# A change to a kernel

A Trainium2 kernel in Tile. Each change is traced through the code before it is run; then its result is given, and at the end why.

## The inputs

From the reference program:

~~~python
D_MODEL = 1024
BATCH = 1
SEQ = 256
DEPTH = 2
N_A = DEPTH // 2
N_B = DEPTH - N_A
MEM_LEN = 256
MEM_HEADS = 4
MEM_HEAD_DIM = D_MODEL // 8
MEM_WIDTH = MEM_HEADS * MEM_HEAD_DIM
CONV_DIM = D_MODEL
CONV_WIDTH = 3
FOX_HEADS = 8
FOX_HEAD_DIM = D_MODEL // FOX_HEADS
FOX_WIDTH = FOX_HEADS * FOX_HEAD_DIM
D_FF = ((8 * D_MODEL // 3 + 255) // 256) * 256
Q_BLOCK = 128
RMS_EPS = 1e-6
NEG_INF = float(np.finfo(np.float32).min)
DEPTH_2 = 1
N_DIFF_HEADS = 4
DIFF_HEAD_DIM = 64
DIFF_WIDTH = N_DIFF_HEADS * 2 * DIFF_HEAD_DIM
N_MLA_HEADS = 4
MLA_NOPE_DIM = 128
MLA_ROPE_DIM = 64
MLA_QK_DIM = MLA_NOPE_DIM + MLA_ROPE_DIM
MLA_V_DIM = 128
MLA_Q_RANK = 384
MLA_KV_RANK = 256
MLA_WIDTH = N_MLA_HEADS * MLA_V_DIM
MIX_WIDTH = DIFF_WIDTH + MLA_WIDTH
IN_WIDTH = 3 * DIFF_WIDTH + MLA_Q_RANK + MLA_KV_RANK + MLA_ROPE_DIM
IN_SPLITS = [DIFF_WIDTH, 2 * DIFF_WIDTH, 3 * DIFF_WIDTH,
             3 * DIFF_WIDTH + MLA_Q_RANK, 3 * DIFF_WIDTH + MLA_Q_RANK + MLA_KV_RANK]
def setup_inputs(seed=0):
    out = dict(first_inputs(seed))
    for name, value in second_inputs(seed + 1).items():
        if name != "x":
            out[name + "_2"] = value
    for name, value in third_inputs(seed + 2).items():
        if name != "x":
            out[name + "_3"] = value
    return out
def setup_inputs(seed=0):
    import zlib
    import numpy as np
    out = dict(_drawn_inputs(seed))
    spreads = {}
    factors = {'mem_norm': 7.947,
     'kv_norm': 4.986,
     'g_q_lat_2': 3.062,
     'rel_bias_3': 2.693,
     'norm_mix_w_3': 5.851,
     'norm_ffn_w_3': 12.444,
     'a_log_3': 3.061,
     'dt_bias_3': 8.0,
     'gdn_norm_w_3': 8.0,
     'q_norm_w_3': 8.0,
     'k_norm_w_3': 8.0,
     'router_b_3': 37.893,
     'b1_3': 23.916,
     'b2_3': 64.0}
    for name, (base, spread) in spreads.items():
        noise = np.random.default_rng([zlib.crc32(name.encode()), seed]).standard_normal(out[name].shape)
        drawn = base * np.exp(spread * noise) if base else spread * noise
        out[name] = __import__('jax').numpy.asarray(drawn.astype(out[name].dtype))
    for name, factor in factors.items():
        out[name] = (out[name] * factor).astype(out[name].dtype)
    return out
~~~

## The kernel

This version passes the check below. Parts that the changes do not touch are left out, as marked.

~~~python
import math
from contextlib import ExitStack, nullcontext
from itertools import chain
import numpy as np
import concourse.bacc as bacc
import concourse.bass as bass
import concourse.tile as tile
from concourse import mybir
from concourse.bass_utils import run_bass_kernel_spmd
F32 = mybir.dt.float32
F32R = mybir.dt.float32r
BF16 = mybir.dt.bfloat16
# ... lines 13 to 15 left out
PSUM = bass.MemoryType.PSUM
# ... lines 17 to 25 left out
BIGS = 4
SMALLS = 64
PARTS = 3
# ... lines 29 to 67 left out
def offsets(table):
    o, at = {}, 0
    for n, w in table:
        o[n] = (at, at + w)
        at += w
    return o, at
# ... lines 74 to 76 left out
def const_table():
# ... lines 78 to 91 left out
    for qb, at, n in ((0, 0, 128), (1, 128, 256)):
        r = qb * 128 + p[:, None] - np.arange(n)[None, :]
        rel[:, at:at + n] = np.where(r >= 0, -r, BIG)
# ... lines 95 to 141 left out
def const_moe():
# ... lines 143 to 153 left out
    put("base", np.where(np.arange(32) < BIGS, 128, SMALLS)[None, :])
# ... lines 155 to 163 left out
CONST2 = {n: CONST.pop(n) for n in ("rel", "cos", "sin", "rot")}
# ... lines 165 to 168 left out
def layouts(i):
# ... lines 170 to 238 left out
    for j, n in enumerate(("lambda_q1", "lambda_k1", "lambda_q2", "lambda_k2")):
# ... lines 240 to 266 left out
class Norm:
    urgent = warm = False
    tag = "aux"
    def __init__(s, net, x, weight=None, eps=D * EPS):
        s.net, s.x, s.weight, s.eps = net, x, weight, eps
    def sums(s, c):
# ... lines 273 to 276 left out
        n.nc.scalar.activation(q, s.x[:, c], AF.Square,
                               scale=1.0 if s.weight is None else s.weight[:, c:c + 1])
# ... lines 279 to 288 left out
class Gained(Norm):
    def __init__(s, net, x, gain, shift=None):
        super().__init__(net, x)
        s.gain, s.shift, s.urgent = gain, shift, shift is not None
        s.parts = [t[:, :, :T if shift is None else T + 2] for t in net.xparts()]
        if shift is not None:
            for i in range(2):
                hi, lo = (t[:, :, T + i] for t in s.parts)
                net.nc.vector.tensor_copy(hi, shift)
                net.nc.vector.tensor_sub(lo, shift, hi.bitcast(F32))
    def step(s, c):
        s.net.gain1(*s.parts, s.x, s.gain, c)
        s.sums(c)
class Modulated(Norm):
# ... lines 303 to 307 left out
    def step(s, c):
        s.sums(c)
        s.net.nc.scalar.activation(s.xa[:, c], s.x[:, c], AF.Copy, scale=s.a[:, c:c + 1])
    def finish(s):
        nc, xa = s.net.nc, s.xa
        for c in range(8):
            nc.vector.tensor_mul(xa[:, c], xa[:, c], s.rstd)
            nc.scalar.activation(xa[:, c], xa[:, c], AF.Identity, bias=s.shift[:, c:c + 1])
            if c % 2 == 0:
                s.net.busy(xa[:, c], "aux", 2)
# ... lines 318 to 332 left out
    def statistics(s, after=None):
# ... lines 334 to 346 left out
class Net:
    def __init__(s, nc, tc, ctx, I, O):
# ... lines 349 to 352 left out
        s.xp = E(tc.tile_pool(name="xp", bufs=1))
        s.hp = E(tc.tile_pool(name="hp", bufs=1))
        s.front = ctx.enter_context(ExitStack())
        s.ps = s.front.enter_context(tc.tile_pool(name="ps", bufs=1, space=PSUM))
# ... lines 357 to 374 left out
    def bank(s, name="mm", shape=(128, 512), tag="mm", bufs=3):
        return s.ps.tile(list(shape), F32, name=name, tag=tag, bufs=bufs)
    def acc(s):
        return [s.ps.tile([128, 2, 256], F32, name=f"acc{i}", tag=f"acc{i}") for i in range(4)]
# ... lines 379 to 400 left out
    def parted(s):
        return [s.hp.tile([128, 2 * UNIT], F32R, name=n, tag=n, bufs=PARTS) for n in ("whi", "wlo")]
    def split(s, hi, lo, x):
        a = s.nc.scalar.activation(hi, x, AF.Copy)
        s.nc.vector.tensor_sub(lo, x, hi.bitcast(F32))
        return a
    def mm3(s, out, w, x, first, last):
        mm = s.nc.tensor.matmul
        mm(out, w[0], x[0], start=first, stop=False, skip_group_check=True)
# ... lines 410 to 413 left out
    def gain1(s, hi, lo, x, g, c):
        h = hi[:, c, :T]
        s.nc.scalar.activation(h, x[:, c], AF.Copy, scale=g[:, c:c + 1])
# ... lines 417 to 423 left out
    def rstd(s, x, n, chunks, scale=1.0, lhs=None, name="rstd", tables=False):
        nc = s.nc
        p = s.bank("ssq", (128, 256), "aux", 1)
        for i, c in enumerate(chunks):
            q = s.sp.tile([128, T], F32, name="sq", tag="sq", bufs=2)
            sq = nc.scalar.activation(q, c, AF.Square)
            nc.tensor.matmul(p, (s.c("ones")[:, :128] if lhs is None else lhs), q, start=i == 0,
# ... lines 431 to 457 left out
    def tables(s, name, after=None):
        load = lambda: s.nc.scalar.preload_act_table_set(name)
        if after is None:
# ... lines 461 to 468 left out
    def ffn(s, nm, w, residual, start=None):
        nc = s.nc
        xg = nm.parts
        acc = s.acc()
        act = {}
        def up(j):
            if nm.shift is None:
                p = s.bank("gu")
                ps = [(p[:, i * T:(i + 1) * T], i == 0) for i in range(2)]
            else:
                ps = [(s.bank("gu", (128, T + 2)), True) for i in range(2)]
            if j == 0 and start is None:
                s.projs([next(w), next(w)], xg, ps)
            else:
                for i in range(2):
                    s.projs([next(w)], xg, ps[i:i + 1])
            if j == 0:
                if start is not None:
                    start()
                s.early = nm.exp
                s.tables(SILU, nm.exp)
            a = s.sp.tile([128, T], F32, name="fa", tag="A")
            (g, _), (u, _) = ps
            b = s.sp.tile([128, T], F32, name="fb", tag="B")
            nc.vector.tensor_mul(a, g[:, :T], nm.rstd)
            if nm.shift is None:
# ... lines 495 to 508 left out
        def down(j):
            d = next(w)
            for c in range(8):
                cs = slice(c * 128, c * 128 + 128)
                s.mm3(acc[c // 2][:, c % 2], (d[0][:, cs], d[1][:, cs]), act[j],
                      j == 0 and c % 2 == 0, j == NF - 1)
        for j in range(NF + 1):
            if j < NF:
                up(j)
            if j:
                down(j - 1)
            next(s.side, None)
        for c in range(8):
            residual(c, acc[c // 2][:, c % 2])
# ... lines 523 to 532 left out
        def f(c, p):
            s.nc.vector.scalar_tensor_tensor(xn[:, c], p, 0.5, x[:, c], op0=ALU.mult, op1=ALU.add)
            then(c)
        return f
    def full_step(s, x, xn, then):
        def f(c, p):
            s.nc.vector.tensor_add(xn[:, c], p, x[:, c])
            then(c)
        return f
    def gated_step(s, x, gate, xn, then):
        def f(c, p):
            s.nc.vector.scalar_tensor_tensor(xn[:, c], p, gate[:, c:c + 1], x[:, c], op0=ALU.mult,
                                             op1=ALU.add)
            then(c)
        return f
    def projs(s, us, xg, ps):
        for k in range(8):
            ks = slice(k * 128, k * 128 + 128)
            for w, (p, first) in zip(us, ps):
                s.mm3(p, (w[0][:, ks], w[1][:, ks]), (xg[0][:, k], xg[1][:, k]), first and k == 0, k == 7)
    def proj(s, w, xg, p, first=True):
        s.projs([w], xg, [(p, first)])
    def out_proj(s, w, ys, residual, then=lambda: None):
        acc = s.acc()
        for j, y in enumerate(ys):
            u = next(w)
            for c in range(8):
                cs = slice(c * 128, c * 128 + 128)
                s.mm3(acc[c // 2][:, c % 2], (u[0][:, cs], u[1][:, cs]), y,
                      j == 0 and c % 2 == 0, j == len(ys) - 1)
        then()
        for c in range(8):
            residual(c, acc[c // 2][:, c % 2])
    def column(s, r, name):
        p = s.bank("colp", (128, 2), "aux", 1)
# ... lines 568 to 573 left out
    def attend(s, h, logits, vs, out, scale=1.0, causal=True, rows=slice(0, 128), deep=2):
        nc = s.nc
        lg = s.bank("lg", (128, 2, 256), f"acc{h % deep}", 1)
# ... lines 577 to 595 left out
        s.weigh(h, e, vs, out, causal, rows, deep)
    def weigh(s, h, e, vs, out, causal=True, rows=slice(0, 128), deep=2):
        nc = s.nc
        pt = s.bank("pt", (128, 2, 256), *((f"acc{2 + h % 2}", 1) if deep == 2 else ()))
        ns = (128, 256) if causal else (256, 256)
        for qb in range(2):
            for kc in range(ns[qb] // 128):
                nc.tensor.transpose(pt[:, kc, qb * 128:(qb + 1) * 128],
                                    e[:, qb, kc * 128:(kc + 1) * 128], s.c("ident"))
        pT = s.sp.tile([128, 2, 256], F32, name="pT", tag="pT", bufs=s.EB)
        lo = 128 if causal else 0
        nc.scalar.activation(pT[:, 0], pt[:, 0], AF.Copy)
        nc.vector.tensor_copy(pT[:, 1, lo:], pt[:, 1, lo:])
        o = s.bank("pv", (128, 256), "aux", 1)
        nc.tensor.matmul(o[rows], vs(0), pT[:, 0], start=True, stop=False, skip_group_check=True)
        nc.tensor.matmul(o[rows, lo:], vs(1), pT[:, 1, lo:], start=False, stop=True,
                         skip_group_check=True)
        out(o[rows])
    def memory_kv(s, mg, mr, mrc, w):
# ... lines 615 to 617 left out
        for h in range(4):
            p = s.bank("mkp", (128, 256))
            s.proj(next(w), mg, p)
            nc.vector.tensor_mul(mk[:, h], p, mr)
        pv = [s.bank(f"mvp{t}") for t in range(2)]
        for g in range(4):
            u = next(w)
# ... lines 625 to 636 left out
    def parts(s, n):
        t = s.ap.tile
        o = []
        for at, m, k in ((0, 8, "mg"), (8, n - 8, "y")):
            if m:
                a, b = (t([128, m, T], F32R, name=k + z, tag=k + z, bufs=1) for z in "hl")
                o += [(a[:, i], b[:, i]) for i in range(m)]
        return o
    def memory_attention(s, w, xg, r, mk, mv, out):
        for h in range(4):
            p = s.bank("qmp", (128, 256))
            s.proj(next(w), xg, p)
# ... lines 649 to 656 left out
    def block1(s, x, following):
# ... lines 658 to 674 left out
        for c in range(8):
            s.gain1(*nm.parts, x, nm.gain, c)
        mem = []
        def memory():
            ms = s.ap.tile([128, 8, T], F32, name="mem", tag="mem", bufs=1)
            for _ in range(WAIT):
# ... lines 681 to 693 left out
        xg, r = nm.parts, nm.rstd
        w = s.stream("wain")
        y = s.parts(12)
        def out(h, p):
            s.split(*y[8 + h], p)
# ... lines 699 to 702 left out
        for c in range(8):
            p = s.bank("up", (128, 256))
            s.proj(next(w), xg, p)
            u = s.sp.tile([128, T], F32, name="u", tag="A")
            nc.vector.tensor_mul(u, p, r2)
            p = s.bank("cp", (128, 256))
            s.proj(next(w), xg, p)
# ... lines 710 to 718 left out
            s.proj(next(w), xg, p)
# ... lines 720 to 738 left out
        s.proj(next(w), kg, p)
        c16 = s.log_sigmoid_cumsum(p, rk)
        kk = s.ap.tile([128, 8, T], F32, name="kk", tag="mem", bufs=1)
        for h in range(8):
            p = s.bank("kp", (128, 256))
            s.proj(next(w), kg, p)
# ... lines 745 to 747 left out
        pv = s.acc()
        for k in range(8):
            u = next(w)
# ... lines 751 to 765 left out
        xg, r = nm.parts, nm.rstd
        w = s.stream("wbq")
        y = s.parts(12)
# ... lines 769 to 772 left out
        for h in range(8):
            p = s.bank("qp", (128, 256))
            s.proj(next(w), xg, p)
# ... lines 776 to 795 left out
    def log1p_exp(s, z, w, tags=("B", "C", "D")):
        nc = s.nc
        e, t, q = (s.sp.tile(list(z.shape), F32, name=n, tag=g) for n, g in
                   zip(("l1e", "l1t", "l1q"), tags))
# ... lines 800 to 811 left out
    def log_sigmoid_cumsum(s, p, r):
        nc = s.nc
        z = s.sp.tile([16, T], F32, name="fz", tag="A")
# ... lines 815 to 829 left out
    def modulation(s, name, bname):
# ... lines 831 to 833 left out
        for n in range(6):
            a = s.xp.tile([128, 1024], F32, name="macc", tag="macc", bufs=1)
            for k in range(8):
# ... lines 837 to 844 left out
                if k == 7:
                    for h in range(2):
                        p = s.bank("modp", (128, 4, 128), "aux", 1)
# ... lines 848 to 864 left out
    def unit(s, w, nm, name):
        p = s.bank(name, (128, T + 2))
        s.proj(next(w), nm.parts, p)
        return p
    def turned(s, w, nm, out, name):
        t = s.sp.tile([128, T], F32, name=name, tag="C")
        s.normed(nm, s.unit(w, nm, name + "p"), t)
        p = s.bank(name + "t", (128, 2, 128), "aux", 1)
        for i in range(2):
            s.nc.tensor.transpose(p[:, i], t[:, i * 128:(i + 1) * 128], s.c("ident"))
        s.nc.scalar.activation(out, p, AF.Copy)
    def latent(s, w, n, nm, gain, name):
        nc = s.nc
        t = s.ap.tile([128, n, T], F32, name=name, tag=name)
        ps = [s.bank("latp", (128, T + 2)) for _ in range(n)]
        s.projs([next(w) for _ in range(n)], nm.parts, [(p, True) for p in ps])
        for c, p in enumerate(ps):
# ... lines 882 to 898 left out
    def block2(s, nm, following):
# ... lines 900 to 919 left out
        p = s.bank("lamp", (128, 2), "aux", 1)
# ... lines 921 to 933 left out
        for c in range(6):
# ... lines 935 to 939 left out
            if c < 4:
                nc.scalar.activation(qn[:, c], p, AF.Copy)
            else:
                t = s.sp.tile([128, T], F32, name="qr", tag="D")
                nc.scalar.activation(t, p, AF.Copy)
                s.rope(qp[:, c - 4], t)
        wk = s.stream("wkvup")
        u = next(wk)
        for h in range(4):
# ... lines 949 to 952 left out
            nc.scalar.activation(kn[:, h], p, AF.Copy)
        u = next(wk)
# ... lines 955 to 964 left out
        y = s.parts(8)
        rel = s.c("rel")
        ns = (128, 256)
        at = (slice(0, 128), slice(128, 384))
        for h in range(4):
# ... lines 970 to 976 left out
            for i in range(2):
                hs = slice(i * 64, i * 64 + 64)
                lg = s.bank("lg", (128, 2, 256), f"acc{i}", 1)
# ... lines 980 to 984 left out
                for qb in range(2):
                    j = 2 * i + qb
                    nc.vector.scalar_tensor_tensor(l[:, at[qb]], rel[:, at[qb]], 2.0 ** (-2.0 * (h + 1)),
                                                   lg[:, qb, :ns[qb]], op0=ALU.mult, op1=ALU.add)
                    nc.vector.tensor_reduce(m[:, j:j + 1], l[:, at[qb]], axis=AX.X, op=ALU.max,
                                            negate=True)
                    nc.scalar.activation(e[:, qb, :ns[qb]], l[:, at[qb]], AF.Exp, bias=m[:, j:j + 1],
# ... lines 992 to 1001 left out
            def out(p, h=h):
                o = s.sp.tile([128, T], F32, name="do", tag="C")
                nc.vector.tensor_copy(o, p)
                r = s.rstd(o, 128, [o], name="dr")
                nc.vector.scalar_tensor_tensor(o, o, gd, r, op0=ALU.mult, op1=ALU.mult)
                s.split(*y[h], o)
            s.weigh(h, es[0], lambda kc, h=h: dv[:, kc, h * 128:(h + 1) * 128], out)
# ... lines 1009 to 1032 left out
    def deltanet(s, w, nm, between):
# ... lines 1034 to 1041 left out
        def bank(name, tag, w=64):
            return s.bank(name, (128, 2, 4, w), tag, 1)
        p = s.unit(w, nm, "sp")
        early = [s.bank("cvp", (128, T + 2)) for _ in range(2)]
        s.projs([next(w) for _ in range(2)], nm.parts, [(a, True) for a in early])
        sr = s.sp.tile([16, T], F32, name="sr", tag="sr", bufs=1)
        s.normed(nm, p, sr, rows=slice(0, 16))
        p = s.bank("spt", (128, 2, 16), "aux", 1)
# ... lines 1050 to 1066 left out
        p = s.bank("gcp", (128, 4, 8), "aux", 1)
        same = s.c("same")
        for j, m in enumerate((s.c("tri"), same, same[:, 0:1].to_broadcast([128, 128]),
# ... lines 1070 to 1095 left out
        def conv(out, c):
            p = early.pop(0) if early else s.unit(w, nm, "cvp")
# ... lines 1098 to 1109 left out
        def sums(x, name):
            p = s.bank(name, (128, 2, 4), "aux", 1)
# ... lines 1112 to 1138 left out
        LT, S, TT, Y = (tile(n, (2, 4, 64)) for n in ("LT", "S", "TT", "Y"))
# ... lines 1140 to 1149 left out
        def diagonal(x, y):
            for i in range(2):
                nc.scalar.activation(x[half[i], :, half[i]], y[half[i]], AF.Copy)
# ... lines 1153 to 1157 left out
        for t in range(2):
            diagonal(SB[:, t], S[:, t])
            nc.scalar.activation(TT[:, t], quad("s1p", f"acc{t}", SB[:, t], lambda h: s.c("id64")),
                                 AF.Copy)
        for b in range(1, 5):
# ... lines 1163 to 1166 left out
            for t in range(2):
                p = quad("yp", f"acc{t}", BB[:, t], lambda h: TT[:, t, h])
                nc.scalar.activation(Y[:, t], p, AF.Copy)
                diagonal(YB[:, t], p)
                p = quad("dtp", f"acc{t}", SB[:, t], lambda h: Y[:, t, h])
                nc.vector.tensor_sub(TT[:, t], TT[:, t], p)
                p = quad("dsp", f"acc{2 + t}", YB[:, t], lambda h: S[:, t, h])
# ... lines 1174 to 1181 left out
        nc.scalar.activation(Y[snd[0], :, :, a], p[snd[0]], AF.Copy)
# ... lines 1183 to 1186 left out
        nc.scalar.activation(S[fst[0], :, :, b], p[fst[0]], AF.Copy, scale=-1.0)
        nc.vector.tensor_scalar(S[fst[1], :, :, b], p[fst[1]], -1.0, None, op0=ALU.mult)
        for t in range(2):
            p = s.bank("ktp", (128, 4, 128), "aux", 1)
            for h in range(4):
                nc.tensor.transpose(p[:, h], ka[:, h, t * 128:(t + 1) * 128], ident)
            for h in range(4):
                nc.scalar.activation(kd[:, t, h], p[:, h], AF.Copy, scale=dk[:, t, h:h + 1])
# ... lines 1195 to 1199 left out
        p = bank("kqp", "aux")
# ... lines 1201 to 1210 left out
        for h in range(4):
            va = s.sp.tile([128, T], F32, name="va", tag="A")
            sl = conv(va, 8 + h)
            p = s.bank("vtp", (128, 2, 128), "aux", 1)
            for t in range(2):
                nc.tensor.transpose(p[:, t], va[:, t * 128:(t + 1) * 128], ident)
            for t in range(2):
                nc.scalar.activation(R[:, t, h], p[:, t], AF.Copy, scale=beta[:, t, h:h + 1])
        s.tables(LN_EXP, sl)
        state = None
        for n in range(4):
# ... lines 1222 to 1224 left out
            if state is not None:
# ... lines 1226 to 1229 left out
                for h in range(4):
                    nc.scalar.activation(e[r, h], p[r, h], AF.Copy, scale=ebr[r, t, h:h + 1])
# ... lines 1232 to 1235 left out
            nc.scalar.activation(u[r, t], p[r], AF.Copy)
            if n < 3:
# ... lines 1238 to 1242 left out
                if state is None:
# ... lines 1244 to 1249 left out
            if state is not None:
# ... lines 1251 to 1253 left out
                for h in range(4):
                    nc.scalar.activation(o[r, t, h], p[r, h], AF.Copy, scale=eg[r, t, h:h + 1])
            p = s.bank("o2p", (128, 4, 128), "aux", 1)
            for h in range(4):
                mm(p[r, h], AT[r, t, h], u[r, t, h], start=True, stop=True)
            if state is None:
                nc.scalar.activation(o[r, t], p[r], AF.Copy)
# ... lines 1261 to 1270 left out
        for t, h in TH:
            nc.scalar.activation(o[:, t, h], o[:, t, h], AF.Copy, scale=f[:, t, h:h + 1])
# ... lines 1273 to 1275 left out
        for h in range(4):
            p = s.bank("otp", (128, 2, 128), f"acc{h}", 1)
# ... lines 1278 to 1285 left out
    def sparse_attention(s, w, nm):
# ... lines 1287 to 1291 left out
        rr = s.sp.tile([8, 512], F32, name="rr", tag="e", bufs=s.EB)
        nc.vector.tensor_copy(rr, p[0:8])
        rd = s.tc.dram_tile([8, 512], F32, name="rd")
        nc.scalar.dma_start(rd, rr)
# ... lines 1296 to 1305 left out
        for c in range(4):
            qi = s.sp.tile([128, T], F32, name="qi", tag="D")
            s.normed(nm, s.unit(w, nm, "qip"), qi)
            for a in range(2):
                h = 2 * c + a
                hs = slice(a * 64, a * 64 + 64)
                lg = s.bank("idx", (128, 2, 256), f"acc{h % 4}", 1)
# ... lines 1313 to 1334 left out
        p = s.bank("qk2", (128, 256), "aux", 1)
# ... lines 1336 to 1372 left out
            def out(p, h=h):
                hs = slice((h % 2) * 64, (h % 2) * 64 + 64)
                s.split(hi[hs, h // 2], lo[hs, h // 2], p)
# ... lines 1376 to 1378 left out
    def mixer3(s, nm):
# ... lines 1380 to 1406 left out
        s.first = []
        def first():
            for k in range(PARTS):
                w, t = s.raw(I["wmoe1"][k]), s.parted()
                s.split(*t, w)
                s.first.append(t)
        s.out_proj(s.stream("wout3"), ya + yb, s.gated_step(x, mod[:, 16:24], xn, step), first)
# ... lines 1414 to 1416 left out
    def moe(s, x, nm, ctx):
# ... lines 1418 to 1421 left out
        s.ps = ctx.enter_context(s.tc.tile_pool(name="pm", bufs=1, space=PSUM))
        s.sp = mp
        aux = lambda n, w: s.bank(n, w, "aux", 2)
# ... lines 1425 to 1432 left out
        lp = aux("lgp", W)
# ... lines 1434 to 1450 left out
        cp = aux("cntp", (128, 64))
# ... lines 1452 to 1457 left out
        tp = aux("selT", (128, 2, 128))
        for t in range(2):
            nc.tensor.transpose(tp[0:32, t], sel[:, t], ident)
        nc.scalar.activation(sT, tp[0:32].rearrange("p a b -> p (a b)"), AF.Copy)
# ... lines 1462 to 1468 left out
        pp = aux("ordp", (128, 3, 32))
# ... lines 1470 to 1481 left out
        for t in range(2):
            for i in range(2):
                p = aux("htp", (128, 4, 128))
# ... lines 1485 to 1496 left out
        p = aux("gatp", (128, 2, 128))
# ... lines 1498 to 1501 left out
        p = aux("gater", W)
        for t in range(2):
            mm(p[:, t], gT[:, t * 128:t * 128 + 128], perm[0:32], start=True, stop=True)
        ghl = mp.tile([128, 2, 32, 2], F32R, name="ghl")
        nc.vector.tensor_copy(ghl[:, :, :, 0], p)
        nc.vector.tensor_sub(ghl[:, :, :, 1], p, ghl[:, :, :, 0].bitcast(F32))
        X, GT, GS, Y, A = {}, {}, {}, {}, {}
        def scatter(r, G):
            p = aux("gtp", (128, 512))
            q, g = p[:, 0:256], p[:, 256:258]
            for t in range(2):
                nc.tensor.transpose(q[:, t * 128:t * 128 + 128], G.bitcast(F32)[:, t], ident)
            for t in range(2):
                mm(g, G[:, t], ghl[:, t, r], start=t == 0, stop=t == 1, skip_group_check=True)
            GT[r] = mp.tile([128, 256], F32R, name="GT", tag="GT", bufs=8)
            GS[r] = mp.tile([128, 1], F32, name="gs", tag="gs", bufs=8)
            def out(r=r):
                nc.scalar.activation(GT[r], q, AF.Copy)
                nc.vector.tensor_reduce(GS[r], g, axis=AX.X, op=ALU.add)
            return out
        def gather(r, n):
            G = mp.tile([128, 2, n, 128], F32R, name="G", tag="G", bufs=1)
            slots, w = ("iota", 128) if n == 2 else ("twice", SMALLS)
            for t in range(2):
                for a in range(n):
                    nc.vector.tensor_scalar(G[:, t, a], k_(slots), pos[:, t, r + a:r + a + 1], None,
                                            op0=ALU.is_equal)
            xg = [mp.tile([128, 8, 2, 128], F32R, name="gx", tag="gx", bufs=3) for _ in range(2)]
            for a in range(n):
                X[r + a] = (xg[a][:, :, 0], xg[a][:, :, 1]) if n == 2 else xg[a // 2][:, :, a % 2]
            def chunk(k):
                p = aux("gp", (128, n, 2, w))
                for i, src in enumerate((hh, hl)):
                    for t in range(2):
                        mm(p[:, :, i], src[:, t, k * 128:(k + 1) * 128], G[:, t, :, 0:w], start=t == 0,
                           stop=t == 1)
                def out():
                    for a in range(2):
                        q = p[:, a] if n == 2 else p[:, 2 * a:2 * a + 2].rearrange("p a b c -> p a (b c)")
                        nc.scalar.activation(xg[a][:, k], q, AF.Copy)
                return out
            return [lambda k=k: chunk(k) for k in range(8)] + [lambda a=a: scatter(r + a, G[:, :, a])
                                                               for a in range(n)]
        big = lambda r: r < BIGS
        expert = {}
        def fetch(what, r, k):
            d, n = (I["wmoe1"], 8) if what == "up" else (I["wmoe2"], 4)
            if r == 0:
                return raw(d[k])
            if r not in expert:
                expert[r] = nc.values_load(order[0:1, r:r + 1], engines=(mybir.EngineType.SP,), min_val=0,
                                           max_val=31)
            return raw(d[bass.ds(expert[r] * n + k, 1)].rearrange("e p c -> (e p) c"))
        def raw(ap):
            s.turn = (s.turn + 1) % (RAWS + 1)
            if s.turn:
                return s.raw(ap)
            w = mp.tile([128, 2 * UNIT], F32, name="rawm", tag="rawm", bufs=1)
            nc.sync.dma_start(w, ap)
            return w
        s.turn = 0
        def parts(what, r, k):
            if what == "up" and r == 0 and k < PARTS:
                return False, s.first[k]
            w = fetch(what, r, k)
            if not big(r) and k == 1:
                return True, (w,)
            t = s.parted()
            s.split(*t, w)
            return False, t
        def terms(r, x, plain, w):
            if big(r):
                return (x[0], w[0]), (x[0], w[1]), (x[1], w[0])
            return ((x.bitcast(F32), w[0]),) if plain else ((x, w[0]), (x, w[1]))
        steps = {}
        def at(r, slot, *fs):
            steps.setdefault((r + slot // 12, slot % 12), []).extend(fs)
        def run(r, slot):
            for f in steps.pop((r, slot), ()):
                f()
        def pair_of(step, r, slot, behind=2):
            at(r, slot, lambda: at(r, slot + behind, step()))
        P = {}
        def up(r):
            p = P[r] = s.bank("p1", (128, 2048), "up", 1)
            for k in range(8):
                x = tuple(z[:, k] for z in X[r]) if big(r) else X[r][:, k]
                ts = terms(r, x, *parts("up", r, k))
                for j, (xi, wi) in enumerate(ts):
                    for n in range(4):
                        ns = slice(n * 512, n * 512 + 512)
                        mm(p[:, ns], xi, wi[:, ns], start=k == 0 and j == 0, stop=False,
                           skip_group_check=True)
                    if j == 0:
                        run(r, k)
            for n in range(4):
# ... lines 1598 to 1606 stand in the diff
                    k = 2 * u + i
                    xk = tuple(z[:, k] for z in a) if big(q) else a[:, k]
                    ts = terms(q, xk, *t)
                    for j, (xi, wi) in enumerate(ts):
                        for n in range(2):
                            c = i * UNIT + n * 512
                            mm(p[:, n * 512:n * 512 + 512], xi, wi[:, c:c + 512], start=k == 0 and j == 0,
                               stop=k == 7 and j == len(ts) - 1, skip_group_check=True)
                    if i == j == 0:
# ... lines 1616 to 1624 stand in the diff
            b = A[r]
            nc.vector.scalar_tensor_tensor(b[:, 1024:2048], b[:, 1024:2048], 1.0, b[:, 0:1024], op0=ALU.add,
                                           op1=ALU.mult)
        def take(r):
            p = P[r]
# ... lines 1630 to 1636 stand in the diff
        def halves(r):
            h = 64 * (r % 2)
            return slice(h, h + 64), slice(64 - h, 128 - h)
        def fold(r, n):
            if big(r):
                return
            own, _ = halves(r)
            ns = slice(n * 1024, n * 1024 + 1024)
# ... lines 1645 to 1655 stand in the diff
            if big(r):
                hi, lo = A[r] = t[:, :, 0], t[:, :, 1]
            else:
                t5 = t.rearrange("p k a (b c) -> p k a b c", b=2)
                hi, lo = t5[:, :, :, 0], t5[:, :, :, 1]
                p = p.rearrange("p k (a c) -> p k a c", a=2)
                A[r], A[r + 1] = t[:, :, 0], t[:, :, 1]
            def out(n):
                ks = slice(4 * n, 4 * n + 4)
                nc.scalar.activation(hi[:, ks], p[:, ks], AF.Copy, scale=1.0 / ALPHA)
                nc.vector.scalar_tensor_tensor(lo[:, ks], p[:, ks], 1.0 / ALPHA, hi[:, ks].bitcast(F32),
                                               op0=ALU.mult, op1=ALU.subtract)
            return out
        def weigh(r, n):
            if n == 0:
                Y[r] = [mp.tile([128, 1024], F32R, name=a, tag=a, bufs=2) for a in ("yh", "yl")]
            yh, yl = Y[r]
            ns = slice(n * 512, n * 512 + 512)
            nc.scalar.activation(yh[:, ns], P[r][:, ns], AF.Copy, scale=GS[r])
            nc.vector.scalar_tensor_tensor(yl[:, ns], P[r][:, ns], GS[r], yh[:, ns].bitcast(F32),
                                           op0=ALU.mult, op1=ALU.subtract)
        g2 = lambda c: mod[:, 40 + c:41 + c]
        def back(p, c, rs, first=True, last=True):
            cs = slice(c * 128, c * 128 + 128)
            ts = [(Y[r][q][:, cs], GT[r]) for r in rs for q in range(2)]
            for i, (y, g) in enumerate(ts):
                mm(p, y, g, start=first and i == 0, stop=last and i == len(ts) - 1, skip_group_check=True)
        def combine(r, c2):
            p = aux("cbp", (128, 2, 256))
            for c in range(2):
                back(p[:, c], 2 * c2 + c, (r, r + 1))
            o = acc[:, 2 * c2:2 * c2 + 2]
            return lambda: nc.vector.tensor_add(o, o, p)
        for f in gather(0, 2):
            f()()
        b1 = mp.tile([128, 2048], F32R, name="b1")
        b = mp.tile([128, 2048], F32, name="braw", tag="gx", bufs=3)
        nc.scalar.dma_start(b, I["b1"])
        b2 = s.xp.tile([32, 1024], F32, name="b2", tag="macc", bufs=1)
        nc.scalar.dma_start(b2, I["b2"])
        er = mp.tile([128, 32], F32R, name="er")
        nc.vector.tensor_copy(er[0:64, 0:BIGS], perm[0:64, 0:BIGS])
        nc.vector.tensor_scalar(er[0:64, BIGS:], perm[0:64, BIGS:], 0.5, None, op0=ALU.mult)
        nc.vector.tensor_scalar(er[64:128], perm[64:128], 0.0, None, op0=ALU.mult)
        acc = s.xp.tile([128, 8, T], F32, name="acc", tag="xgl", bufs=1)
        def bias1():
            s.tables(SILU, nc.scalar.activation(b1, b, AF.Copy))
            nc.vector.tensor_sub(b1[32:64], b[32:64], b1[32:64].bitcast(F32))
        def bias2(c2):
            p = aux("b2p", (128, 2, 256))
# ... lines 1706 to 1712 stand in the diff
            q = r - 1 if r < BIGS else r - 2
            d = {0: (), 1: (), BIGS: (BIGS - 2,), BIGS + 1: (), BIGS + 2: (BIGS - 1,)}.get(
                r, (r - 2,) if r < BIGS else (r - 3,))
            for z in d:
                at(r, 1, lambda z=z: weigh(z, 0))
                at(r, 2, lambda z=z: weigh(z, 1))
                if z % 2:
                    for c2 in range(4):
                        pair_of(lambda z=z, c2=c2: combine(z - 1, c2), r, 4 + c2, 1)
            t = r - 1 if r <= BIGS else r - 2 if r % 2 == 0 else -1
            if t >= 0:
                at(r, 0, lambda t=t: activate(t))
                at(r, 1, lambda t=t: silu(t))
                at(r, 2, lambda t=t: gated(t))
                def turned(t=t, r=r):
                    out = turn(t)
                    at(r, 6, lambda: out(0))
# ... lines 1730 to 1762 stand in the diff
                elif r == BIGS:
                    half = down(BIGS - 1, r)
                    next(half)
                    next(half)
                    run(r, 10)
                    run(r, 11)
                else:
                    run(r, 8)
                    run(r, 9)
                    for _ in half:
# ... lines 1773 to 1803 stand in the diff
            weigh(31, 1)
            for c in range(8):
                back(ps[c // 2][:, c % 2], c, (31,), False)
                nc.vector.scalar_tensor_tensor(acc[:, c], ps[c // 2][:, c % 2], g2(c), acc[:, c],
                                               op0=ALU.mult, op1=ALU.add)
                if c % 2:
                    nc.sync.dma_start(s.O["out"][:, c - 1:c + 1], acc[:, c - 1:c + 1])
        s.overflow(mp, n_over, acc, sel, gate, more, k_("iota"), k_("before"), hh, hl, g2)
    def places(s, pos, sel, before):
        nc = s.nc
        mm = nc.tensor.matmul
        p = s.bank("posp", (128, 2, 32), "aux", 2)
        mm(p[:, 0], before, sel[:, 0], start=True, stop=True)
        mm(p[:, 1], before, sel[:, 1], start=True, stop=False)
        mm(p[:, 1], s.c("ones")[:, :128], sel[:, 0], start=False, stop=True)
        nc.vector.scalar_tensor_tensor(pos, p, 1.0, sel, op0=ALU.add, op1=ALU.mult)
        nc.vector.tensor_scalar(pos, pos, -1.0, None, op0=ALU.add)
    def most(s, mp, sel, base):
        nc = s.nc
        p = s.bank("cnt", (128, 32), "aux", 2)
        for t in range(2):
            nc.tensor.matmul(p, s.c("ones")[:, :128], sel[:, t], start=t == 0, stop=t == 1)
        over = mp.tile([128, 32], F32, name="over")
        nc.vector.tensor_sub(over, p, base)
        top = mp.tile([128, 1], F32, name="top")
        nc.vector.tensor_reduce(top, over, axis=AX.X, op=ALU.max)
        topi = mp.tile([128, 1], mybir.dt.int32, name="topi")
        nc.vector.tensor_scalar(topi, top, 0.0, None, op0=ALU.max)
        return nc.values_load(topi[0:1, 0:1], min_val=0, max_val=T)
    def overflow(s, mp, n, acc, sel, gate, more, iota, before, hh, hl, g2):
        nc = s.nc
        pgd = s.tc.dram_tile([32, 128, 4], F32, name="pgd")
        with s.tc.If(n > 0):
            pos = mp.tile([128, 2, 32], F32, name="poso", tag="ex")
            s.places(pos, sel, before)
            q = s.bank("below", (128, 32), "aux", 2)
            nc.tensor.matmul(q, s.c("ones")[0:32, :128], more[0:32], start=True, stop=True)
            base = mp.tile([128, 32], F32, name="baseo", tag="kr")
            nc.vector.tensor_scalar(base, q, 31.5 - BIGS, 128.0 - SMALLS, op0=ALU.is_gt, op1=ALU.mult)
            nc.vector.tensor_scalar(base, base, float(SMALLS), None, op0=ALU.add)
            pg = mp.tile([128, 32, 4], F32, name="pg", tag="tp", bufs=1)
            for t in range(2):
                nc.vector.tensor_sub(pg[:, :, t], pos[:, t], base)
                nc.vector.tensor_copy(pg[:, :, 2 + t], gate[:, t])
            nc.scalar.dma_start(pgd.rearrange("e p c -> p e c"), pg)
            s.past(mp, pgd, 0.0, acc, iota, hh, hl, g2)
        with s.tc.If(n > 128):
            s.past(mp, pgd, -128.0, acc, iota, hh, hl, g2)
    def past(s, mp, pgd, shift, acc, iota, hh, hl, g2):
        nc, I = s.nc, s.I
        mm = nc.tensor.matmul
        ident, ones = s.c("ident"), s.c("ones")
        aux = lambda n, w: s.bank(n, w, "aux", 2)
        with s.tc.For_i(0, 32) as e:
            c4 = mp.tile([128, 4], F32, name="c4", tag="gs", bufs=8)
            nc.sync.dma_start(c4, pgd[bass.ds(e, 1)].rearrange("e p c -> (e p) c"))
            G = mp.tile([128, 2, 128], F32, name="Go", tag="G", bufs=1)
            for t in range(2):
                nc.vector.tensor_scalar(c4[:, t:t + 1], c4[:, t:t + 1], shift, None, op0=ALU.add)
                nc.vector.tensor_scalar(G[:, t], iota, c4[:, t:t + 1], None, op0=ALU.is_equal)
            GT = mp.tile([128, 256], F32, name="GTo", tag="GT", bufs=8)
            q = aux("gto", (128, 2, 128))
            for t in range(2):
                nc.tensor.transpose(q[:, t], G[:, t], ident)
            nc.vector.tensor_copy(GT, q.rearrange("p a b -> p (a b)"))
            gs = mp.tile([128, 1], F32, name="gso", tag="gs", bufs=8)
            q = aux("gso", (128, 1))
# ... lines 1871 to 1874 left out
            for k in range(8):
                q = aux("xo", (128, 128))
                ks = slice(k * 128, k * 128 + 128)
                for i, (src, t) in enumerate(((hh, 0), (hh, 1), (hl, 0), (hl, 1))):
                    mm(q, src[:, t, ks].bitcast(F32), G[:, t], start=i == 0, stop=i == 3)
                nc.vector.tensor_copy(xg[:, k], q)
            def product(x, w, width, tag, b=None):
                p = s.bank("po", (128, width), tag, 1)
                for u in range(4 * width // UNIT):
                    r = s.raw(w[bass.ds(e * (4 * width // UNIT) + u, 1)].rearrange("e p c -> (e p) c"))
                    for i in range(4):
                        k, m = divmod(2 * u + i // 2, width // UNIT)
                        c = m * UNIT + i % 2 * 512
                        mm(p[:, c:c + 512], x[:, k], r[:, i * 512:i * 512 + 512], start=k == 0,
                           stop=k == 7 and b is None, skip_group_check=True)
                for m in range(width // UNIT if b is not None else 0):
# ... lines 1891 to 1897 left out
            p = product(xg, I["wmoe1"], 2048, "up", I["b1"])
# ... lines 1899 to 1910 left out
            for k in range(8):
                q = aux("bto", (128, 128))
                nc.tensor.transpose(q, b[:, k * 128:(k + 1) * 128], ident)
                nc.vector.tensor_copy(bt[:, k], q)
            p = product(bt, I["wmoe2"], 1024, "p2")
# ... lines 1916 to 1919 left out
            for c in range(8):
                q = aux("yo", (128, 256))
                mm(q, y[:, c * 128:(c + 1) * 128], GT, start=True, stop=True)
                nc.vector.scalar_tensor_tensor(acc[:, c], q, g2(c), acc[:, c], op0=ALU.mult, op1=ALU.add)
        nc.sync.dma_start(s.O["out"], acc)
def build(nc, tc, I, O):
    with ExitStack() as ctx:
# ... lines 1927 to 1931 left out
        for _ in range(8):
# ... lines 1933 to 1969 left out
~~~

## The check

Each version is built for the chip and then run in the instruction-level simulator with its race detector on. The run must end, and the outputs must be finite and agree with the reference within bounds. A version can fail by a data race, a semaphore race, a deadlock, NaN or inf, wrong values, a read of memory that it has not written, or a refusal by the build. The simulator fills memory that was never written with NaN and refuses most reads of bytes that still belong to an earlier tile. Tile gives a tile its slot at its first write; tiles of one tag take their slots in the order in which the code first writes them, while other ready work may be reordered; a deadlock over slots is found when the kernel is built.

## Change 1, to the kernel above

~~~diff
--- before.py
+++ after.py
@@ -1598,9 +1598,9 @@
                 ns = slice(n * 512, n * 512 + 512)
                 mm(p[:, ns], er[:, r:r + 1].to_broadcast([128, 128]), b1[:, ns], start=False, stop=True,
                    skip_group_check=True)
-        def down(q, r, tag="p2"):
+        def down(q, r, p=None):
             a = A.pop(q)
-            p = P[q] = s.bank("p2", (128, 1024), tag, 1)
+            p = P[q] = s.bank("p2", (128, 1024), "p2", 1) if p is None else p
             for u in range(4):
                 t = parts("down", q, u)
                 for i in range(2):
@@ -1616,9 +1616,6 @@
                         run(r, 8 + u)
                 run(r, 8 + u)
                 yield
-        def bound(b, g, u):
-            nc.vector.tensor_scalar(b[:, 0:1024], g, 7.0, None, op0=ALU.min)
-            nc.vector.tensor_scalar(b[:, 1024:2048], u, 7.0, -7.0, op0=ALU.min, op1=ALU.max)
         def silu(r):
             nc.scalar.activation(A[r][:, 0:1024], A[r][:, 0:1024], AF.Silu, scale=ALPHA)
         def gated(r):
@@ -1630,7 +1627,9 @@
             if big(r) or r % 2 == 0:
                 A[r] = mp.tile([128, 2048], F32, name="ml", tag="ml", bufs=1)
             if big(r):
-                return bound(A[r], p[:, 0:1024], p[:, 1024:2048])
+                nc.vector.tensor_scalar(A[r][:, 0:1024], p[:, 0:1024], 7.0, None, op0=ALU.min)
+                nc.scalar.activation(A[r][:, 1024:2048], p[:, 1024:2048], AF.Copy)
+                return
             own, other = halves(r)
             for ns in (slice(0, 1024), slice(1024, 2048)):
                 nc.scalar.activation(A[r - r % 2][own, ns], p[other, ns], AF.Copy)
@@ -1645,11 +1644,13 @@
             b = A[r - r % 2][own, ns]
             nc.vector.tensor_add(b, b, P[r][own, ns])
         def activate(r):
+            b = A[r]
             if not big(r):
-                bound(A[r], A[r][:, 0:1024], A[r][:, 1024:2048])
-        def turn(r):
+                nc.vector.tensor_scalar(b[:, 0:1024], b[:, 0:1024], 7.0, None, op0=ALU.min)
+            nc.vector.tensor_scalar(b[:, 1024:2048], b[:, 1024:2048], 7.0, -7.0, op0=ALU.min, op1=ALU.max)
+        def turn(r, p=None):
             b = A[r]
-            p = s.bank("atp", (128, 8, 128), "p2", 1)
+            p = s.bank("atp", (128, 8, 128), "p2", 1) if p is None else p
             t = mp.tile([128, 8, 2, 128], F32R, name="tp", tag="tp", bufs=1)
             for k in range(8):
                 nc.tensor.transpose(p[:, k], b[:, 1024 + k * 128:1152 + k * 128], ident)
@@ -1706,7 +1707,7 @@
             for c in range(2):
                 cs = slice((2 * c2 + c) * 128, (2 * c2 + c) * 128 + 128)
                 mm(p[:, c], b2[:, cs], gT, start=True, stop=True)
-            nc.scalar.activation(acc[:, 2 * c2:2 * c2 + 2], p, AF.Copy)
+            return lambda: nc.scalar.activation(acc[:, 2 * c2:2 * c2 + 2], p, AF.Copy)
         at(0, 3, bias1)
         n_over = s.most(mp, sr, k_("base"))
         for r in range(32):
@@ -1730,33 +1731,32 @@
                     at(r, 7, lambda: out(1))
                 at(r, 3, turned)
             if r != 0:
-                at(r, 9 if r == BIGS else 10, lambda r=r: take(r))
-                at(r, 9 if r == BIGS else 10, lambda r=r: fold(r, 0))
-                at(r, 9 if r == BIGS else 11, lambda r=r: fold(r, 1))
-            if r == 3 or r % 4 == 2 and BIGS < r < 30:
-                g = r + 1 if r == 3 else r + 2
-                spots = [(3, k) for k in range(12)] if r == 3 else (
+                early = r in (BIGS, 31)
+                at(r, 9 if early else 10, lambda r=r: take(r))
+                at(r, 9 if early else 10, lambda r=r: fold(r, 0))
+                at(r, 9 if early else 11, lambda r=r: fold(r, 1))
+            if r == 2:
+                for c2 in range(4):
+                    pair_of(lambda c2=c2: bias2(c2), r, 3 + c2)
+            if r in (1, 3) or r % 4 == 2 and BIGS < r < 30:
+                g = r + 1 if r < BIGS else r + 2
+                spots = [(r, k) for k in range(12)] if r < BIGS else (
                     [(r, 8 + k) for k in range(4)] + [(r + 1, k) for k in range(8)])
                 def begin(g=g, spots=spots):
-                    for f, (rr, k) in zip(gather(g, 4), spots):
+                    for f, (rr, k) in zip(gather(g, 2 if big(g) else 4), spots):
                         if (rr, k) == spots[0]:
                             at(rr, k + 2, f())
                         else:
                             pair_of(f, rr, k)
                 at(*spots[0], begin)
+        at(31, 10, lambda: activate(30))
         order_ = s.tc.manual_schedule(engines={mybir.EngineType.PE, mybir.EngineType.Activation,
                                                mybir.EngineType.DVE})
         with order_:
             for r in range(32):
                 up(r)
                 if r == 0:
-                    for f in gather(2, 2):
-                        f()()
-                    for c2 in range(4):
-                        bias2(c2)
                     take(0)
-                    for k in range(8, 12):
-                        run(0, k)
                 elif r < BIGS or r > BIGS + 1:
                     for _ in down(r - 1 if r < BIGS else r - 2, r):
                         pass
@@ -1773,31 +1773,32 @@
                         pass
                     run(r, 10)
                     run(r, 11)
-            activate(30)
             silu(30)
-            weigh(29, 0)
-            weigh(29, 1)
             gated(30)
-            out = turn(30)
+            u = s.bank("tail", (128, 2048), "up", 1)
+            out = turn(30, u[:, 0:1024].rearrange("p (a b) -> p a b", b=128))
+            d = down(30, 32, u[:, 1024:2048])
+            def left():
+                weigh(29, 0)
+                weigh(29, 1)
+            at(32, 8, lambda: (out(0), out(1), left()))
             for c2 in range(4):
-                combine(28, c2)()
-                if c2 % 2:
-                    out(c2 // 2)
-            for _ in down(30, 32):
+                pair_of(lambda c2=c2: combine(28, c2), 32, 10 + c2 // 2, 1)
+            for _ in d:
                 pass
-            d = down(31, 33, "up")
-            next(d)
-            weigh(30, 0)
-            next(d)
-            weigh(30, 1)
+            d = down(31, 33)
             next(d)
             for c in range(8):
                 nc.vector.scalar_tensor_tensor(acc[:, c], acc[:, c], g2(c), x[:, c], op0=ALU.mult,
                                                op1=ALU.add)
+            next(d)
+            next(d)
+            weigh(30, 0)
+            weigh(30, 1)
             for _ in d:
                 pass
-            p = s.bank("cbl", (128, 4, 256), "p2", 1)
-            ps = [p[:, 0:2], p[:, 2:4], aux("cbl", (128, 2, 256)), aux("cbl", (128, 2, 256))]
+            ps = [u[:, i * 512:i * 512 + 512].rearrange("p (a b) -> p a b", b=256) for i in range(2)] + [
+                aux("cbl", (128, 2, 256)) for _ in range(2)]
             for c in range(8):
                 back(ps[c // 2][:, c % 2], c, (30,), c % 2 == 0, False)
             weigh(31, 0)
~~~

### Trace

1. Hunks in order.
- `down` takes an optional PSUM view `p` instead of a tag.
- `bound` is removed.
- `take` of a big expert now bounds only columns 0:1024 and copies columns 1024:2048 on ScalarE.
- `activate` does the remaining bounds in place on the `ml` tile.
- `turn` takes an optional PSUM view.
- `bias2` returns its evacuation as a lambda.
- The schedule moves `take(31)` and its folds to slot 9, bias2 to r = 2, gather(2, 2) to r = 1 and activate(30) to (31, 10). The r == 0 block loses its direct gather, its bias2 calls and its run of slots 8 to 11.
- The tail takes a new "up" tile `u` (2048 fp32, 4 banks). It is split between turn(30) and down(30). `out`, weigh(29) and combine(28) become steps of r = 32, down(31) uses "p2", and the final `ps` uses `u`.

2. PSUM total. Tag "up" is 2048 fp32, or 4 banks; "p2" is 1024, or 2 banks; "aux" with bufs 2 is 2 banks. That makes 8. `u` has the same shape and tag as "p1", so no bank is added.

3. The bounds. A big `take` does `min` 7 on the first half and `AF.Copy` on the second. Then `activate` runs `tensor_scalar(b[:, 1024:2048], ..., 7.0, -7.0, op0=ALU.min, op1=ALU.max)`. Small experts get both lines in `activate`. Every element is bounded before `silu` at (r, 1) and `gated` at (r, 2), since activate is at (r, 0). PSUM reads by ScalarE and VectorE are legal. The values match the old ones.

4. Does gather(2, 2) at r = 1 find its slots? Tag "gx" has 3 slots. After `gather(0, 2)` and `braw` they hold X[0], X[1] and `b`. `bias1` at (0, 3) finishes with `b`, and up(0) finishes with X[0]. The first writes of the two new tiles come at (1, 2), while only X[1] is held. Two slots are free. At r = 3, gather(4, 4) needs two tiles while X[3] is held; X[1] and X[2] are finished. The count fits.

The ten functions sit at slots (1, 0) to (1, 9), with the last out at (1, 11). They are therefore complete before up(2).

5. Is anything lost with the removed `run(0, 8..11)` in the r == 0 block? For r = 0 the printed lines register bias1 at (0, 3); `r != 0` guards take. gather now starts at r = 1. No printed step lands at (0, 8) to (0, 11).

6. bias2 at r = 2. `pair_of(..., r, 3 + c2)` gives steps at slots 3 to 6 and evacuations at 5 to 8. Slots 0 to 7 run in up(2), and slot 8 runs in down(1, 2). The first reader of acc is the combine for z = 1 at r = 3, from slot 4 on. acc is written before it is read.

7. take(31) at (31, 9). P[31] is complete after up(31). down(29, 31) runs slots 8 to 11. At slot 9 take(31), fold(31, 0) and fold(31, 1) follow in list order, and at slot 10 activate(30) follows. After the loop come silu(30) and gated(30). The "up" slot is free once the folds have read P[31], so `u` can be written. This order holds.

8. turn(30, `u[:, 0:1024]` viewed as [128, 8, 128]). The eight transposes write banks 0 and 1 of `u`. `t = mp.tile([128, 8, 2, 128], ..., name="tp")` is created, and A[30], A[31] become views `t[:, :, 0]` and `t[:, :, 1]` of it. Nothing inside turn writes `t`; only `out(n)` does, through `hi[:, ks]` and `lo[:, ks]`. When does `out` run?

9. Earlier rounds put `out(0)` at (r, 6) and `out(1)` at (r, 7), both inside up(r) before down starts at slot 8. In the old tail both ran inside the combine loop, before down(30, 32). Now the only calls are in `at(32, 8, lambda: (out(0), out(1), left()))`.

10. Who runs (32, 8)? `d = down(30, 32, ...)` is a generator, so nothing executes at that line. `for _ in d` starts it. It does `a = A.pop(30)`, then u = 0: `t = parts("down", 30, 0)`; i = 0, k = 0, `xk = a[:, 0]`; terms gives `(x, w[0]), (x, w[1])`; then `mm(p[:, n * 512:...], xi, wi[...])`. Only after matmuls does it reach `if i == j == 0:` with `run(r, 8 + u)`, or the `run(r, 8 + u)` before `yield`.

Under either nesting of the `if`, at least the k = 0, j = 0 matmuls for n = 0 and 1 are issued before run(32, 8), and so before any write to the new "tp" tile.

11. Could an earlier call pop (32, 8)? The loop ends at r = 31, whose runs use r = 31. Between the `at` line and `for _ in d` only pair_of registrations occur. No call closes it.

The matmul therefore reads `t[:, 0, 0]`, a tile without any write. Under the stated rule it does not yet own a slot, and PE order is fixed by `manual_schedule` at that position. No read-after-write dependency on `out(0)` can exist, because `out(0)` is traced later. Those bytes are unwritten, or belong to the earlier "tp" tile (turn(28)).

12. The combine pairs: `pair_of(lambda c2=c2: combine(28, c2), 32, 10 + c2 // 2, 1)`. For c2 = 0 and 1 the step is at slot 10 and the add at (32, 11), which is run. For c2 = 2 and 3 the step is at slot 11 and the add at slot 12, that is `(32 + 12 // 12, 0)` = (33, 0). down(31, 33) runs only (33, 8) to (33, 11), and no up(33) exists.

The additions for acc chunks 4 to 7 are dropped, so experts 28 and 29 are missing there. This is a second, independent fault of value.

13. The rest of the tail. down(31, 33) takes "p2" after weigh(29) has read P[29] in `left()`, so that slot frees. weigh(30) reads `u[:, 1024:2048]`. The final `ps` uses `u[:, 0:1024]`, whose reader `out` is done by then. Two groups at columns 0:256 and 256:512 of one bank keep `c % 2 == 0` for start. The PSUM page of the Trainium skill says a first-matmul flag clears the whole bank's bits; here only the even chunk sets it, so the odd one overwrites cleared bits. Sound.

14. Weighing. Step 11 is a certain read of an unwritten tile and is met before the results exist. Step 12 is certain wrong output, but can only show at the comparison. The builder might instead refuse the slotless read, or stall on it, which the printed text does not settle. The forecast is that the first failure is the read of the "tp" tile before its write.

Verdict before the run: it reads memory that it has not written, or goes out of bounds (chance of passing: 3 in 100).

### Result

The version read memory that it had not written, or went out of bounds.

~~~text
RuntimeError: Attempt to read data for sbuf tensor tp_28003 (id: 3233) accessed memory that's potentially conflicting with
  - tp_27649 (line 1654, 
~~~

## Trying a fix

Steps 10 and 11 found it: the message's `tp_28003` is likely turn(30)'s tile, read unwritten; `tp_27649`, given line 1654 before the cut, is likely turn(28)'s. Both `out` calls must precede down(30, 32). Step 12's lost additions need slots ending by (32, 11).

~~~diff
--- before.py
+++ after.py
@@ -1782,7 +1782,9 @@
                 weigh(29, 0)
                 weigh(29, 1)
-            at(32, 8, lambda: (out(0), out(1), left()))
+            out(0)
+            out(1)
+            at(32, 8, left)
             for c2 in range(4):
-                pair_of(lambda c2=c2: combine(28, c2), 32, 10 + c2 // 2, 1)
+                pair_of(lambda c2=c2: combine(28, c2), 32, 9 + c2 // 2, 1)
             for _ in d:
                 pass
~~~

Both halves of the "tp" tile are now written before the first matmul of down(30, 32) is traced. Combines start at slots 9 and 10, after weigh(29) at 8, and add at 10 and 11, before acc is scaled. The four combines still share two "aux" slots; the last two matmul groups wait for adds that do not depend on them. A value fault hidden earlier remains the main risk, but the recount finds none. Chance of passing: 88 in 100.

The patched version passed the check.

The pass confirms that `out(0)` and `out(1)` before down(30, 32) remove the refused read; the patched version was not run on a chip. The patch cures the fault. It still issues the first matmuls of down(30, 32) ahead of weigh(29), since `left` stays at slot 8; only the deferral of the two `out` calls goes. The line that moves the combines was not run alone.

## Why change 1 failed

The rule comes from the given check: a tile gets its slot at its first write, and most reads of bytes that still belong to an earlier tile are refused. In straight-line code, without a dependency added by hand, a write traced after its reader does not become that reader's dependency. Before the change, both `out` calls stood in the combine loop ahead of `for _ in down(30, 32)`.

For the second fault: a deferred step runs only if a later `run` names its slot. The old tail called each combine and its addition directly, so none could be lost.

A chip would likely be harmed (not run): by the code's order the first two matmuls of down(30, 32), issued before the step at (32, 8), take leftover activations in place of expert 30's, giving wrong sums.

The trace in hindsight. The forecast made before the first run was right, and by the real cause: steps 9 to 11 decided it. Step 14's doubt, that the builder "might instead refuse the slotless read, or stall on it", is settled: the run reached the read and was refused there. Of step 11's two cases, the message shows the second, bytes of an earlier "tp" tile.

Step 12's second fault recounts correctly, but no run showed it. The patched version does not have it: `9 + c2 // 2` puts the additions at slots 10 and 11, both run by down(30, 32).

To carry over. When a tile's fill is moved into a deferred step, find the call that pops that step and check whether the consumer's first read is issued before it. Check also that every deferred slot, after its carry at 12, is one that some later `run` names.
